# Feed-forward weight staging: split weight tiles kept in DRAM for later blocks, a new split of the weight buffers, higher priority for the PSUM reads of the seven-product path, and the next block's activations left in SBUF during block 0

A Trainium2 kernel in Tile, reviewed for correctness before it was run.

## The reference

~~~python
import math
import jax, jax.numpy as jnp
from jax import lax
import numpy as np
D_MODEL = 1024
BATCH = 1
SEQ = 2048
DEPTH = 1
DN_HEADS = 4
DN_HEAD_DIM = 128
DN_WIDTH = DN_HEADS * DN_HEAD_DIM
DN_QKV_WIDTH = 3 * DN_WIDTH
DN_CONV = 4
DN_CHUNK = 64
SWA_HEADS = 8
SWA_KV_HEADS = 2
SWA_HEAD_DIM = 64
SWA_GROUP = SWA_HEADS // SWA_KV_HEADS
SWA_WIDTH = SWA_HEADS * SWA_HEAD_DIM
SWA_KV_WIDTH = SWA_KV_HEADS * SWA_HEAD_DIM
WINDOW = 128
SWA_BLOCK = 128
REL_BUCKETS = 32
REL_MAX_DIST = 128
N_BRANCHES = 2
D_FF = ((8 * D_MODEL // 3 + 255) // 256) * 256
D_IN = DN_QKV_WIDTH + DN_WIDTH + 2 * DN_HEADS + SWA_WIDTH + 2 * SWA_KV_WIDTH + N_BRANCHES * D_MODEL
EPS = 1e-6
kernel_name = "hybrid_gdn_swa_gated_merge"
def rms_norm(x, gain):
    xf = x.astype(jnp.float32)
    y = xf * lax.rsqrt(jnp.mean(xf * xf, axis=-1, keepdims=True) + EPS)
    return (y * gain.astype(jnp.float32)).astype(x.dtype)
def l2_norm(x):
    xf = x.astype(jnp.float32)
    return xf * lax.rsqrt(jnp.sum(xf * xf, axis=-1, keepdims=True) + EPS)
def causal_dwconv(x, w):
    k = w.shape[0]
    return lax.conv_general_dilated(
        x, w[:, None, :], window_strides=(1,), padding=((k - 1, 0),),
        dimension_numbers=("NWC", "WIO", "NWC"), feature_group_count=x.shape[-1])
def chunk_gated_delta_rule(q, k, v, g, beta):
    B, S, H, DK = q.shape
    DV = v.shape[-1]
    C = DN_CHUNK
    NC = S // C
    q = q * (DK ** -0.5)
    def to_chunks(t):
        return t.reshape(B, NC, C, H, t.shape[-1]).transpose(0, 3, 1, 2, 4)
    qc, kc, vc = to_chunks(q), to_chunks(k), to_chunks(v)
    gc = jnp.cumsum(g.reshape(B, NC, C, H).transpose(0, 3, 1, 2), axis=-1)
    bc = beta.reshape(B, NC, C, H).transpose(0, 3, 1, 2)[..., None]
    k_beta = kc * bc
    v_beta = vc * bc
    idx = jnp.arange(C)
    lower_incl = idx[:, None] >= idx[None, :]
    strict_lower = idx[:, None] > idx[None, :]
    decay = jnp.exp(jnp.where(lower_incl, gc[..., :, None] - gc[..., None, :], -jnp.inf))
    a_mat = jnp.where(strict_lower, jnp.einsum("bhncd,bhnsd->bhncs", k_beta, kc) * decay, 0.0)
    lhs = a_mat + jnp.eye(C, dtype=a_mat.dtype)
    rhs = jnp.concatenate([v_beta, k_beta * jnp.exp(gc)[..., None]], axis=-1)
    sol = lax.linalg.triangular_solve(lhs, rhs, left_side=True, lower=True, unit_diagonal=True)
    u, w = sol[..., :DV], sol[..., DV:]
    qk = jnp.einsum("bhncd,bhnsd->bhncs", qc, kc) * decay
    def step(state, inp):
        q_i, k_i, u_i, w_i, g_i, qk_i = inp
        v_new = u_i - jnp.einsum("bhck,bhkv->bhcv", w_i, state)
        o_i = (jnp.einsum("bhck,bhkv->bhcv", q_i * jnp.exp(g_i)[..., None], state)
               + jnp.einsum("bhcs,bhsv->bhcv", qk_i, v_new))
        g_last = g_i[..., -1]
        k_dec = k_i * jnp.exp(g_last[..., None] - g_i)[..., None]
        state = state * jnp.exp(g_last)[..., None, None] + jnp.einsum("bhck,bhcv->bhkv", k_dec, v_new)
        return state, o_i
    xs = tuple(jnp.moveaxis(t, 2, 0) for t in (qc, kc, u, w, gc, qk))
    state0 = jnp.zeros((B, H, DK, DV), jnp.float32)
    _, o = lax.scan(step, state0, xs)
    return o.transpose(1, 0, 3, 2, 4).reshape(B, S, H, DV)
def gated_deltanet_branch(qkv, z, b_raw, a_raw, conv_w, a_log, dt_bias, out_gain):
    B, S, _ = qkv.shape
    qkv = jax.nn.silu(causal_dwconv(qkv, conv_w))
    q, k, v = jnp.split(qkv, 3, axis=-1)
    q = l2_norm(q.reshape(B, S, DN_HEADS, DN_HEAD_DIM))
    k = l2_norm(k.reshape(B, S, DN_HEADS, DN_HEAD_DIM))
    v = v.reshape(B, S, DN_HEADS, DN_HEAD_DIM).astype(jnp.float32)
    beta = jax.nn.sigmoid(b_raw.astype(jnp.float32))
    g = -jnp.exp(a_log.astype(jnp.float32)) * jax.nn.softplus(a_raw.astype(jnp.float32) + dt_bias.astype(jnp.float32))
    o = chunk_gated_delta_rule(q, k, v, g, beta)
    o = rms_norm(o, out_gain) * jax.nn.silu(z.reshape(B, S, DN_HEADS, DN_HEAD_DIM).astype(jnp.float32))
    return o.reshape(B, S, DN_WIDTH).astype(qkv.dtype)
def t5_causal_bucket(dist):
    n = jnp.maximum(dist, 0)
    max_exact = REL_BUCKETS // 2
    nf = jnp.maximum(n, 1).astype(jnp.float32)
    large = max_exact + (jnp.log(nf / max_exact) / math.log(REL_MAX_DIST / max_exact)
                         * (REL_BUCKETS - max_exact)).astype(jnp.int32)
    large = jnp.minimum(large, REL_BUCKETS - 1)
    return jnp.where(n < max_exact, n, large)
def sliding_window_branch(q, k, v, q_gain, k_gain, sinks, rel_bias):
    B, S, _ = q.shape
    NB = S // SWA_BLOCK
    q = rms_norm(q.reshape(B, S, SWA_HEADS, SWA_HEAD_DIM), q_gain)
    k = rms_norm(k.reshape(B, S, SWA_KV_HEADS, SWA_HEAD_DIM), k_gain)
    v = v.reshape(B, S, SWA_KV_HEADS, SWA_HEAD_DIM)
    qb = q.reshape(B, NB, SWA_BLOCK, SWA_KV_HEADS, SWA_GROUP, SWA_HEAD_DIM).astype(jnp.float32)
    def band(t):
        tp = jnp.pad(t, ((0, 0), (SWA_BLOCK, 0), (0, 0), (0, 0)))
        tp = tp.reshape(B, NB + 1, SWA_BLOCK, SWA_KV_HEADS, SWA_HEAD_DIM)
        return jnp.concatenate([tp[:, :-1], tp[:, 1:]], axis=2).astype(jnp.float32)
    kb, vb = band(k), band(v)
    logits = jnp.einsum("bnqkgd,bnskd->bnkgqs", qb, kb) * (SWA_HEAD_DIM ** -0.5)
    qi = jnp.arange(SWA_BLOCK)[:, None]
    kj = jnp.arange(2 * SWA_BLOCK)[None, :]
    dist = SWA_BLOCK + qi - kj
    in_window = (dist >= 0) & (dist < WINDOW)
    key_pos = (jnp.arange(NB)[:, None] - 1) * SWA_BLOCK + jnp.arange(2 * SWA_BLOCK)[None, :]
    mask = in_window[None, :, :] & (key_pos >= 0)[:, None, :]
    bias = rel_bias.astype(jnp.float32)[t5_causal_bucket(dist)]
    bias = bias.transpose(2, 0, 1).reshape(SWA_KV_HEADS, SWA_GROUP, SWA_BLOCK, 2 * SWA_BLOCK)
    logits = jnp.where(mask[None, :, None, None], logits + bias, -jnp.inf)
    sink = sinks.astype(jnp.float32).reshape(SWA_KV_HEADS, SWA_GROUP)[None, None, :, :, None, None]
    m = jnp.maximum(jnp.max(logits, axis=-1, keepdims=True), sink)
    p = jnp.exp(logits - m)
    denom = jnp.sum(p, axis=-1, keepdims=True) + jnp.exp(sink - m)
    out = jnp.einsum("bnkgqs,bnskd->bnqkgd", p / denom, vb)
    return out.reshape(B, S, SWA_WIDTH).astype(q.dtype)
def split_combined(p):
    sizes = (DN_QKV_WIDTH, DN_WIDTH, DN_HEADS, DN_HEADS, SWA_WIDTH, SWA_KV_WIDTH, SWA_KV_WIDTH,
             N_BRANCHES * D_MODEL)
    return jnp.split(p, np.cumsum(sizes)[:-1].tolist(), axis=-1)
def setup_inputs(seed: int = 0) -> dict:
    key = jax.random.key(seed)
    ks = jax.random.split(key, 20)
    f32 = jnp.float32
    L = DEPTH
    def nrm(k, shape, scale):
        return jax.random.normal(k, shape, f32) * scale
    dt = jnp.exp(jax.random.uniform(ks[5], (L, DN_HEADS), f32, math.log(1e-3), math.log(1e-1)))
    return {
        "x": nrm(ks[0], (BATCH, SEQ, D_MODEL), 1.0),
        "attn_norm": 1.0 + nrm(ks[1], (L, D_MODEL), 0.02),
        "w_in": nrm(ks[2], (L, D_MODEL, D_IN), D_MODEL ** -0.5),
        "dn_conv": nrm(ks[3], (L, DN_CONV, DN_QKV_WIDTH), DN_CONV ** -0.5),
        "dn_a_log": jnp.log(jax.random.uniform(ks[4], (L, DN_HEADS), f32, 1.0, 16.0)),
        "dn_dt_bias": dt + jnp.log(-jnp.expm1(-dt)),
        "dn_out_norm": 1.0 + nrm(ks[6], (L, DN_HEAD_DIM), 0.02),
        "swa_q_norm": 1.0 + nrm(ks[7], (L, SWA_HEAD_DIM), 0.02),
        "swa_k_norm": 1.0 + nrm(ks[8], (L, SWA_HEAD_DIM), 0.02),
        "swa_sinks": nrm(ks[9], (L, SWA_HEADS), 0.5),
        "rel_bias": nrm(ks[10], (REL_BUCKETS, SWA_HEADS), 0.1),
        "w_branch_dn": nrm(ks[11], (L, DN_WIDTH, D_MODEL), DN_WIDTH ** -0.5),
        "w_branch_swa": nrm(ks[12], (L, SWA_WIDTH, D_MODEL), SWA_WIDTH ** -0.5),
        "w_out": nrm(ks[13], (L, D_MODEL, D_MODEL), D_MODEL ** -0.5),
        "ffn_norm": 1.0 + nrm(ks[14], (L, D_MODEL), 0.02),
        "w_gate": nrm(ks[15], (L, D_MODEL, D_FF), D_MODEL ** -0.5),
        "w_up": nrm(ks[16], (L, D_MODEL, D_FF), D_MODEL ** -0.5),
        "w_down": nrm(ks[17], (L, D_FF, D_MODEL), D_FF ** -0.5),
    }
def reference(x, attn_norm, w_in, dn_conv, dn_a_log, dn_dt_bias, dn_out_norm, swa_q_norm,
              swa_k_norm, swa_sinks, rel_bias, w_branch_dn, w_branch_swa, w_out, ffn_norm,
              w_gate, w_up, w_down):
    B, S, _ = x.shape
    for l in range(DEPTH):
        h = rms_norm(x, attn_norm[l])
        proj = h @ w_in[l]
        dn_qkv, dn_z, dn_b, dn_a, sq, sk, sv, gate_raw = split_combined(proj)
        y_dn = gated_deltanet_branch(dn_qkv, dn_z, dn_b, dn_a, dn_conv[l], dn_a_log[l],
                                     dn_dt_bias[l], dn_out_norm[l])
        y_swa = sliding_window_branch(sq, sk, sv, swa_q_norm[l], swa_k_norm[l], swa_sinks[l], rel_bias)
        gates = jax.nn.sigmoid(gate_raw.astype(jnp.float32)).astype(x.dtype)
        gates = gates.reshape(B, S, N_BRANCHES, D_MODEL)
        merged = gates[:, :, 0] * (y_dn @ w_branch_dn[l]) + gates[:, :, 1] * (y_swa @ w_branch_swa[l])
        x = x + merged @ w_out[l]
        h2 = rms_norm(x, ffn_norm[l])
        x = x + (jax.nn.silu(h2 @ w_gate[l]) * (h2 @ w_up[l])) @ w_down[l]
    return x
_drawn_inputs = setup_inputs
def setup_inputs(seed=0):
    import zlib
    import numpy as np
    out = dict(_drawn_inputs(seed))
    spreads = {}
    factors = {'attn_norm': 4.384,
     'dn_out_norm': 8.0,
     'swa_q_norm': 8.0,
     'swa_k_norm': 8.0,
     'swa_sinks': 200.0,
     'rel_bias': 24.277,
     'ffn_norm': 13.859}
    for name, (base, spread) in spreads.items():
        noise = np.random.default_rng([zlib.crc32(name.encode()), seed]).standard_normal(out[name].shape)
        drawn = base * np.exp(spread * noise) if base else spread * noise
        out[name] = __import__('jax').numpy.asarray(drawn.astype(out[name].dtype))
    for name, factor in factors.items():
        out[name] = (out[name] * factor).astype(out[name].dtype)
    return out
~~~

## The kernel before

This version passed the check below.

Parts that the change does not touch are left out, as marked.

~~~python
from contextlib import ExitStack
import numpy as np
import concourse.bass as bass
import concourse.tile as tile
from concourse import mybir
from concourse._compat import with_exitstack
F32 = mybir.dt.float32
F32R = mybir.dt.float32r
I32 = mybir.dt.int32
AF = mybir.ActivationFunctionType
ALU = mybir.AluOpType
AX = mybir.AxisListType
P = 128
S = 2048
D = 1024
KT = D // P
TB = 512
NT = TB // P
NB = S // TB
NH = 4
NQ = 8
DH = 64
DFF = 2816
NF = DFF // P
FSPLIT = (4, 4, 4, 4, 6)
NU = 60
ND = 6
WR = 8
WB = 5
PLAIN = 2
PSUB = 2
LANES = 2
GATES_AT = 2
PRIO = 300
HOP = 220
SLACK = 30
EPS = 1e-6
NEG = -1e30
C_ID, C_SL, C_U, C_BS, C_M16, C_M32, C_BLK = range(7)
C_I16 = 7 * P
NCST = 7 * P + 16
PARS = (KT, KT, 48, 1, 2, 2 * NH, NQ)
KEYS = (
    [("dn", h, ty) for h in range(NH) for ty in range(4)] + [("sq", u) for u in range(4)]
    + [("g", m, a) for m in range(KT) for a in range(2)] + [("br", a, j) for a in range(2) for j in range(KT // 2)]
    + [("wo", hf, u) for hf in range(2) for u in range(4)]
    + [("up", f, a) for f in range(NF) for a in range(2)]
    + [("down", part, hf, u) for part in range(len(FSPLIT)) for hf in range(2) for u in range(FSPLIT[part] // 2)])
UNITS = {k: i for i, k in enumerate(KEYS)}
class Estimate:
    def __init__(self):
        self.now = 0.0
        self.done = 0.0
        self.free = {}
        self.ready = {}
        self.banks = {}
        self.seq = 0
    def bank(self):
        return min(self.banks.values())[1] + HOP if len(self.banks) == 8 else 0.0
    def note(self, eng, name, args, kw):
        aps = [(k, a) for k, a in list(enumerate(args)) + list(kw.items()) if hasattr(a, "tensor")]
        outs = [a for k, a in aps if k in ("out", "accum_out", 0) and (k or "out" not in kw)]
        ins = [a for k, a in aps if not any(a is o for o in outs)]
        n = max(int(np.prod([d[1] for d in list(a.ap)[1:]])) for _, a in aps)
        start = max([self.now, self.free.get(eng, 0.0)] + [self.ready.get(a.tensor.name, 0.0) + HOP for a in ins])
        if eng == "tensor":
            n = int(np.prod([d[1] for d in list(outs[0].ap)[1:]]))
            f32 = any(a.dtype == F32 for a in ins)
            end = start + max(n / 2.4 * (1 if not f32 else 2 if name == "transpose" else 4), 107 if f32 or n > 64 else 53)
            self.now = end
        else:
            end = start + {"vector": 70 + n / 0.96, "scalar": 160 + n / 1.4, "gpsimd": 100 + n * 2.2}[eng]
            self.free[eng] = end
            self.done = max(self.done, end)
        for a in outs:
            self.ready[a.tensor.name] = end
        for a in outs + ins:
            if a.tensor.name in self.banks or eng == "tensor" and a is outs[0]:
                self.seq += 1
                self.banks[a.tensor.name] = (self.seq, end)
                if len(self.banks) > 8:
                    self.banks.pop(min(self.banks, key=lambda k: self.banks[k][0]))
class Noted:
    def __init__(self, obj, est, name=None):
        self.obj, self.est, self.name = obj, est, name
    def __getattr__(self, k):
        f = getattr(self.obj, k)
        if self.name is None:
            return Noted(f, self.est, k) if k in ("vector", "scalar", "gpsimd", "tensor") else f
        if k == "dma_start":
            return f
# ... lines 92 to 96 left out
class Emitter:
    def __init__(self, ctx, tc, ins, out, nblocks):
# ... lines 99 to 103 left out
        pool = lambda name, bufs, **kw: ctx.enter_context(tc.tile_pool(name=name, bufs=bufs, **kw))
        self.cp = pool("const", 1)
        self.tp = pool("tiny", 2)
        self.wp = pool("w", 3)
        self.up = pool("u", NU)
        self.dp = pool("d", ND)
        self.bp = pool("b", 1)
        self.kp = pool("kept", 1, space=bass.MemoryType.DRAM)
        self.kept = {}
        self.nkept = 0
        self.unstored = []
        self.pacc = pool("acc", 8, space=bass.MemoryType.PSUM)
        self.nsub = 0
    def u(self, shape, dt=F32, name="u"):
        return self.up.tile([P] + list(shape), dt, name=name, tag="u")
    def d(self, shape, dt=F32, name="d"):
        return self.dp.tile([P] + list(shape), dt, name=name, tag="d")
    def pair(self, name):
        return [self.u([TB], F32R, name=name) for _ in range(2)]
    def tiny(self, shape, name, bufs=2):
        return self.tp.tile([P] + list(shape), F32, name=name, tag=name, bufs=bufs)
    def acc(self):
        return self.pacc.tile([P, TB], F32, name="acc", tag="acc")
    def aux(self):
        return self.pacc.tile([P, TB], F32, name="aux", tag="acc")
    def load_raw(self, src, n=TB):
        raw = self.wp.tile([P, 528], F32, name="wraw", tag="wraw", bufs=WR)
        self.raw.sync.dma_start(out=raw[:, :n], in_=src)
        return raw[:, :n]
    def either(self):
        self.nsub += 1
        return self.raw.vector if self.nsub > 6 and self.nsub % PSUB else self.raw.gpsimd
    def split_raw(self, r, n=TB):
        t = self.wp.tile([P, 2, 528], F32R, name="whl", tag="whl", bufs=WB)
# ... lines 138 to 141 left out
    def keep(self, t, shape):
        d = self.kp.tile([P] + shape, F32, name="wk", tag="wk%d" % self.nkept)
        self.nkept += 1
        self.unstored.append((d, t))
        return d
    def store_kept(self):
        for d, t in self.unstored:
            self.raw.sync.dma_start(out=d, in_=t)
        self.unstored = []
    def load_kept(self, d, n=TB):
        t = self.wp.tile([P, 2, 528], F32R, name="whl", tag="whl", bufs=WB)
        self.raw.sync.dma_start(out=t[:, :, :n].bitcast(F32), in_=d)
        return t
    def weights(self, key, a):
        n = (a * 264 if key[0] == "skv" else 1024) // 2
        h = a // 2
        src = self.w_skv[key[1]] if key[0] == "skv" else self.w_all[UNITS[key]]
        hl = []
        if key in self.kept:
            self.store_kept()
            ts = [self.load_kept(d, n) for d in self.kept[key]]
        else:
            raws = [self.load_raw(src[:, j * n:(j + 1) * n], n) for j in range(2)]
            self.store_kept()
            ts = [self.split_raw(r, n) for r in raws]
            if self.nblocks > 1:
                self.kept[key] = [self.keep(t[:, :, :n].bitcast(F32), [2, n]) for t in ts]
        for t in ts:
            hl.append([t[:, e, :n].rearrange("p (a m) -> p a m", a=h) for e in range(2)])
        return lambda k: (hl[k // h][0][:, k % h], hl[k // h][1][:, k % h])
    def quad(self, keys, m, h):
        return self.w_all[UNITS[keys[m]]][:, h * TB:(h + 1) * TB]
    def four(self, keys):
        v, gp = self.raw.vector, self.raw.gpsimd
        got = {n: self.load_raw(self.quad(keys, m, h))
               for n, m, h in (("A11", 0, 0), ("A12", 0, 1), ("A21", 1, 0), ("A22", 1, 1))}
        self.store_kept()
        def group(m):
            hl = [[t[:, e, :TB].rearrange("p (a m) -> p a m", a=4) for e in range(2)]
                  for t in [self.split_raw(got["A%d%d" % (m + 1, h + 1)]) for h in range(2)]]
            return lambda k: (hl[k // 4][0][:, k % 4], hl[k // 4][1][:, k % 4])
        def sums():
            kept = self.kept[keys] = {}
            for n, x, y, op, eng in (("S1", "A21", "A22", ALU.add, v), ("S2", "S1", "A11", ALU.subtract, v),
                                     ("S3", "A11", "A21", ALU.subtract, gp), ("S4", "A12", "S2", ALU.subtract, gp)):
                got[n] = self.u([TB], name="ws")
                eng.tensor_tensor(out=got[n], in0=got[x], in1=got[y], op=op)
                kept[n] = self.keep(got[n], [TB])
        return group, sums
    def seven(self, keys):
        own = {"A11": (0, 0), "A12": (0, 1), "A22": (1, 1)}
        self.store_kept()
        def of(name):
            t = self.split_raw(self.load_raw(self.quad(keys, *own[name]) if name in own else self.kept[keys][name]))
            return [t[:, e, :TB].rearrange("p (a m) -> p a m", a=4) for e in range(2)]
        return of
    def product(self, ps, w, H, operand, start=True):
        mm = self.nc.tensor.matmul
        for k in range(4):
            hi, lo = H[k][operand]
            for i, (l, r) in enumerate(((w[0], hi), (w[0], lo), (w[1], hi))):
                mm(ps, l[:, k], r, start=start and k == 0 and i == 0, stop=k == 3 and i == 2, skip_group_check=not start)
            yield 0
    def mm3(self, ps, lh, ll, rh, rl, first, last):
        mm = self.nc.tensor.matmul
        mm(ps, lh, rh, start=first, stop=False)
        mm(ps, lh, rl, start=False, stop=False)
        mm(ps, ll, rh, start=False, stop=last)
    def chan_gemm(self, ps, w, acts, k0=0):
        n = len(acts)
        for k, a in enumerate(acts):
            self.mm3(ps, *w(k0 + k), a[0], a[1], k == 0, k == n - 1)
            yield 0
    def tok_mm(self, ps, a, ts, wk, first, last):
        mm = self.nc.tensor.matmul
        mm(ps, a[0][:, ts], wk[0], start=first, stop=False)
        mm(ps, a[1][:, ts], wk[0], start=False, stop=False)
        mm(ps, a[0][:, ts], wk[1], start=False, stop=last)
    def spawn(self, gen):
        self.sides.append([gen, self.est.now])
    def drive(self, dense):
        est = self.est
        est.now = 0.0
        while True:
            side = next((x for x in self.sides if x[1] <= est.now), None)
            if side is not None and est.bank() > est.now:
                side = None
            if side is None and dense is not None:
                step = next(dense, 1)
                if step == 1:
                    dense = None
                elif callable(step):
                    while not step():
                        self.side_step(min(self.sides, key=lambda x: x[1]))
                continue
            if side is None:
                if not self.sides:
                    return
                side = min(self.sides, key=lambda x: x[1])
            self.side_step(side)
    def side_step(self, side):
        est = self.est
        est.now = max(est.now, side[1], est.bank())
        est.done = 0.0
        with self.tc.high_priority(PRIO):
            step = next(side[0], self)
        if step is self:
            self.sides.remove(side)
        elif isinstance(step, (int, float)):
            side[1] = est.now + step
        else:
            side[1] = (est.done if step is None else max(est.ready[t.tensor.name] for t in step)) + HOP + SLACK
    def rsqrt(self, y, x, t):
        v = self.nc.vector
# ... lines 256 to 262 left out
    def setup(self):
        nc, cp = self.nc, self.cp
        self.x0 = [self.load_tile(0, nc.sync)]
        self.c = cp.tile([P, NCST + sum(PARS)], F32, name="cst_sb")
        nc.sync.dma_start(out=self.c, in_=self.cst)
        for t in range(1, NT):
            self.x0.append(self.load_tile(t, nc.sync))
        self.ccar = cp.tile([P, 12, 3], F32, name="ccar")
        nc.vector.memset(self.ccar, 0.0)
        self.state = cp.tile([P, NH, P], F32, name="state")
# ... lines 273 to 278 left out
        self.blk = cp.tile([P, P], F32R, name="blk")
        self.slr = cp.tile([P, P], F32R, name="slr")
# ... lines 281 to 284 left out
        self.qg = cp.tile([P, 1], F32, name="qg")
        self.nea = cp.tile([P, NH], F32, name="nea")
        self.kcar = cp.tile([P, 2, 2, P], F32R, name="kcar")
        self.vcar = cp.tile([P, P], F32, name="vcar")
        self.bias = cp.tile([P, NQ, 2 * P], F32, name="bias")
# ... lines 290 to 298 left out
    def band_bias(self):
# ... lines 300 to 312 left out
        kept = self.kp.tile([8, 384], F32, name="kept", tag="kept")
        nc.scalar.dma_start(out=kept, in_=tab[0:8, :])
        bt = [self.u([2, 2 * P], name="bt") for _ in range(4)]
        for i in range(4):
            rows = bass.AP(tensor=kept.tensor, offset=kept.offset + i * 768, ap=[[1, P], [384, 2], [1, 2 * P]])
            nc.scalar.dma_start(out=bt[i], in_=rows)
        yield 0
# ... lines 320 to 326 left out
    def norm_stats(self, xs, xns, nm, single=False):
        nc, v = self.nc, self.nc.vector
        st = self.tiny([4, NT], nm)
        for ts in [slice(t, t + 1) for t in range(NT)] if single else [slice(0, NT)]:
            for t in range(NT)[ts]:
                for hf in range(2):
# ... lines 333 to 340 left out
    def norm_T(self, xns, gain, hs):
        nc = self.nc
        for k in range(KT):
# ... lines 344 to 349 left out
            nc.vector.scalar_tensor_tensor(out=h[1], in0=ps, scalar=g, in1=h[0], op0=ALU.mult, op1=ALU.subtract)
            hs.append(h)
            yield 0
    def norm_S(self, xns, gain, H, hs):
        nc, v, gp = self.nc, self.nc.vector, self.nc.gpsimd
        fs, hl = {}, {}
        def turned(kk):
            ps = self.aux()
# ... lines 358 to 360 left out
            ff, g = f.rearrange("p a n -> p (a n)"), gain[:, kk:kk + 1]
            if hs is None:
                nc.scalar.activation(ff, ps, AF.Copy, scale=g)
                return
            hl[kk] = h = self.pair("h")
            nc.scalar.activation(h[0], ps, AF.Copy, scale=g)
            v.scalar_tensor_tensor(out=h[1], in0=ps, scalar=g, in1=h[0], op0=ALU.mult, op1=ALU.subtract)
            if kk % 2:
                nc.scalar.activation(ff, ps, AF.Copy, scale=g)
            else:
                v.tensor_scalar(out=ff, in0=ps, scalar1=g, scalar2=None, op0=ALU.mult)
        def split(src, eng):
# ... lines 373 to 375 left out
            return hi, lo
        if hs is not None:
            for kk in range(KT):
                turned(kk)
                hs.append(hl[kk])
                yield 0
        for k in range(4):
            for kk in (k, k + 4) if hs is None else ():
                turned(kk)
                yield 0
# ... lines 386 to 391 left out
            v.tensor_tensor(out=tb[:, 1], in0=b21, in1=ta[:, 1], op=ALU.subtract)
            if hs is None:
                one = self.u([2, 256], F32R, name="hb")
                nc.scalar.activation(one[:, 0], b11, AF.Copy)
                v.tensor_tensor(out=one[:, 1], in0=b11, in1=one[:, 0], op=ALU.subtract)
                o = {"B11": (one[:, 0], one[:, 1])}
                two = split(f2, v)
            else:
                o = {"B11": tuple(e[:, 0:256] for e in hl[k])}
                two = [e.rearrange("p (a n) -> p a n", a=2) for e in hl[k + 4]]
            for names, (hi, lo) in ((("B21", "B22"), two), (("T1", "T2"), split(ta, v)), (("T3", "T4"), split(tb, gp))):
                for i, n in enumerate(names):
                    o[n] = (hi[:, i], lo[:, i])
            H.append(o)
            yield 0
    def load_tile(self, t, eng):
# ... lines 408 to 411 left out
    def load_x(self, b, xs, wait):
        for t in range(NT):
            xs.append(self.load_tile(b * NT + t, self.nc.scalar))
            yield wait
    def norm1(self, b, hs):
        xs = [] if b else self.x0
        if b:
            yield from self.load_x(b, xs, 2500)
# ... lines 420 to 422 left out
        yield
        if not b:
            self.derived()
    def norm2(self, b, x1, H, hs):
# ... lines 427 to 429 left out
        if b == 0:
            yield from self.norm_T(xns, self.g2, hs)
        else:
            yield from self.norm_S(xns, self.g2, H, hs if b + 1 == self.nblocks else None)
        yield
    def skv(self, b, hs):
        nc, v = self.nc, self.nc.vector
        r = type("R", (), {})()
        r.ready = r.scales = False
        accs = [self.acc() for _ in range(NT)]
        for half in range(2):
            w = self.weights(("skv", half), 4)
            for j in range(2):
                for t in range(NT):
                    for k in range(2 * j, 2 * j + 2):
                        self.tok_mm(accs[t][:, 0:264], hs[half * 4 + k], slice(t * P, (t + 1) * P), w(k),
                                    half == 0 and k == 0, half == 1 and k == 3)
                        yield 0
        self.kvn = r
        self.spawn(self.skv_post(r, accs))
        yield 0
    def skv_post(self, r, accs):
# ... lines 452 to 467 left out
        for a in range(2):
            kn = self.u([NT, 2, DH], name="kn")
            rs = st[:, 1].rearrange("p (t a) -> p t a", a=2)[:, :, a].unsqueeze(2).broadcast_to([P, NT, DH])
            for d in range(2):
                v.tensor_tensor(out=kn[:, :, d], in0=kr[:, :, a], in1=rs, op=ALU.mult)
            kns.append(kn)
        yield
        r.kth, r.ktl = [], []
        for a in range(2):
# ... lines 477 to 481 left out
            v.tensor_tensor(out=kl, in0=ps, in1=kh, op=ALU.subtract)
            r.kth.append(kh)
            r.ktl.append(kl)
            yield 0
        r.ready = True
        N16 = [P, NT, NH]
        be = self.tiny([NT, NH], "be")
# ... lines 489 to 520 left out
        gs = self.tp.tile([P, 2, NH, NT], F32R, name="gs", tag="gs")
# ... lines 522 to 563 left out
    def swa_tile(self, b, t, kv, qn, ys):
# ... lines 565 to 577 left out
        blocks = [1] if first else [0, 1]
        cs = slice(P, 2 * P) if first else slice(0, 2 * P)
        Ls, sts, pts = [[], []], [], []
        for a in range(2):
            st = self.tiny([4, 4], "ast", bufs=4)
            sts.append(st)
            for e in range(2):
                ps = self.aux().rearrange("p (h k) -> p h k", h=2)
                L = self.u([2, 2 * P], name="L")
                Ls[a].append(L)
                for i in range(2):
                    for ks, kh, kl in self.keys(b, kv, t, a):
                        o = ps[:, i, ks]
                        q = qT[e][:, a * 2 + i]
# ... lines 592 to 604 left out
            for h in range(4):
                L = Ls[a][h % 2][:, h // 2, cs]
                nc.scalar.activation(L, L, AF.Exp, bias=nm[:, h:h + 1], accum_out=den[:, h:h + 1])
            v.tensor_tensor(out=den, in0=den, in1=es, op=ALU.add)
            v.reciprocal(out=den, in_=den)
            if not first:
                for L in Ls[a]:
                    v.tensor_tensor(out=L[:, :, P:], in0=L[:, :, 0:P], in1=L[:, :, P:], op=ALU.add)
            for h in range(4):
                L = Ls[a][h % 2][:, h // 2, P:]
                if h % 2:
                    nc.scalar.activation(L, L, AF.Copy, scale=den[:, h:h + 1])
                else:
                    v.tensor_scalar(out=L, in0=L, scalar1=den[:, h:h + 1], scalar2=None, op0=ALU.mult)
            yield None if a else 0
        for a in range(2):
            ps = self.aux()
# ... lines 622 to 626 left out
            for kb in blocks:
                pT[kb] = self.u([4, P], name="pT")
                m = (self.sl, self.um)[kb]
                gp.tensor_tensor(out=pT[kb], in0=both, in1=m.unsqueeze(1).broadcast_to([P, 4, P]), op=ALU.mult)
            pts.append(pT)
            yield None if a else 0
        ps = self.aux()
        for kb in blocks:
            for a in range(2):
                vv = self.vcar if (kb == 0 and t == 0) else kv.vt[:, t - 1 + kb]
                nc.tensor.matmul(ps[a * 64:(a + 1) * 64], vv[:, a * DH:(a + 1) * DH], pts[a][kb].rearrange("p h q -> p (h q)"),
                                 start=kb == blocks[0], stop=kb == 1)
        for g in range(4):
            (nc.scalar.copy if g % 2 else v.tensor_copy)(out=ys[g][:, t * P:(t + 1) * P], in_=ps[:, g * P:(g + 1) * P])
        yield 0
    def keys(self, b, kv, t, a):
        if t:
            ks = slice((t - 1) * P, (t + 1) * P)
            return [(slice(0, 2 * P), kv.kth[a][:, ks], kv.ktl[a][:, ks])]
        own = (slice(P, 2 * P), kv.kth[a][:, 0:P], kv.ktl[a][:, 0:P])
        return ([(slice(0, P), self.kcar[:, 0, a], self.kcar[:, 1, a])] if b else []) + [own]
    def dn_proj(self, hs, hd):
        r = type("R", (), {})()
        self.dn[hd] = r
        r.st = self.tiny([10, NT], "dst", bufs=6)
        r.s2, r.gz, r.ready = [], None, False
        for ty in range(3):
            w = self.weights(("dn", hd, ty), 8)
            ps = self.acc()
            yield from self.chan_gemm(ps, w, hs)
            self.spawn(self.dn_post(r, hd, ty, ps))
            yield 0
    def dn_post(self, r, hd, ty, ps):
# ... lines 660 to 674 left out
        if ty < 2:
            r.s2.append(cv)
        yield
        ps = self.aux()
# ... lines 679 to 698 left out
        if ty == 2:
            r.vb = self.u([NT, P], name="vb")
            v.tensor_tensor(out=r.vb, in0=pv, in1=st[:, 4].unsqueeze(2).broadcast_to([P, NT, P]), op=ALU.mult)
            r.ready = True
        yield 0
    def dn_z(self, hs, hd):
# ... lines 705 to 712 left out
    def dn_cores(self, dn, ys, lane):
        for hd in range(lane, NH, LANES):
            while hd not in dn or not dn[hd].ready:
                yield 500
            yield from self.dn_core(hd, dn[hd], ys)
    def dn_core(self, hd, r, ys):
# ... lines 719 to 735 left out
        B = self.u([NT, P], name="B")
        QE = self.u([NT, P], name="QE")
# ... lines 738 to 754 left out
        bch = self.tp.tile([P, 2, NT, 16], F32R, name="bch", tag="bch")
# ... lines 756 to 758 left out
        for q in range(2):
            e = self.bp.tile([P, NT, 15, 15], F32R, name="be", tag="be", bufs=2)
            (gp, v)[q].tensor_tensor(out=e, in0=bch[:, q, :, 1:].unsqueeze(2).broadcast_to([P, NT, 15, 15]),
                                     in1=self.i16[:, 0:15].unsqueeze(1).unsqueeze(3).broadcast_to([P, NT, 15, 15]),
                                     op=ALU.mult)
            be.append(e)
        for c in range(NT):
            decayed(QE, pss[1], c)
        bls = []
        for lev in range(2):
            bl = self.u([NT, P], name="bl")
            gp.tensor_tensor(out=bl, in0=B, in1=bc4(self.mlev[lev]), op=ALU.mult)
            bls.append(bl)
        yield be
        bb = self.bp.tile([P, NT, 15, 15], F32, name="bb", tag="bb", bufs=1)
# ... lines 774 to 784 left out
        R = self.u([NT, P], name="R")
# ... lines 786 to 790 left out
        for lev in range(2):
# ... lines 792 to 794 left out
            T = self.u([NT, P], name="T")
# ... lines 796 to 800 left out
            W = self.u([NT, P], name="W")
# ... lines 802 to 813 left out
        T = self.u([NT, 64], name="T")
# ... lines 815 to 819 left out
        W = self.u([NT, 64], name="W")
# ... lines 821 to 827 left out
        O = self.u([NT, P], name="O")
        S_ = self.state[:, hd]
        for c in range(NT):
# ... lines 831 to 840 left out
            w = self.tp.tile([P, P], F32, name="wv", tag="wv", bufs=4)
# ... lines 842 to 858 left out
        yield
        while r.gz is None:
            yield 1000
        ps = self.aux()
# ... lines 863 to 868 left out
    def gates(self, hs, m):
        nc = self.nc
        G = [self.u([TB], name="G") for _ in range(2)]
# ... lines 872 to 877 left out
    def branch(self, ysw, m):
        G = self.G[m]
# ... lines 880 to 884 left out
    def merge(self, ydn, m):
        nc, v = self.nc, self.nc.vector
        G = self.G.pop(m)
        if m % 2 == 0:
            self.wbr = self.weights(("br", 0, m // 2), 8)
        ps = self.acc()
        yield from self.chan_gemm(ps, self.wbr, ydn, k0=4 * (m % 2))
        v.scalar_tensor_tensor(out=G[0], in0=G[0], scalar=1.0, in1=ps, op0=ALU.add, op1=ALU.mult)
        v.tensor_tensor(out=G[0], in0=G[0], in1=G[1], op=ALU.add)
        mt = self.pair("mt")
        nc.scalar.activation(mt[0], G[0], AF.Copy, scale=0.5)
        v.scalar_tensor_tensor(out=mt[1], in0=G[0], scalar=0.5, in1=mt[0], op0=ALU.mult, op1=ALU.subtract)
        self.mt[m] = mt
    def tok_gemm(self, key, acts, consume):
        n = len(acts)
        for half in range(2):
            accs = [self.acc() for _ in range(NT)]
            for u in range(n // 2):
                w = self.weights(key + (half, u), 2)
                for t in range(NT):
                    for k in range(2):
                        self.tok_mm(accs[t], acts[u * 2 + k], slice(t * P, (t + 1) * P), w(k),
                                    u == 0 and k == 0, u == n // 2 - 1 and k == 1)
                        yield 0
            for t in range(NT):
                consume(half, t, accs[t])
    def ffn_up(self, b, H, hs, f):
        keys = (("up", f, 0), ("up", f, 1))
        if b == 0:
            group, sums = self.four(keys)
        elif b + 1 == self.nblocks and f < PLAIN:
            group, sums = lambda m: self.raw_weights(keys[m]), lambda: None
        else:
            return self.ffn_seven(H, keys)
        return self.ffn_eight(hs, group, sums)
    def raw_weights(self, key):
        hl = [[t[:, e, :TB].rearrange("p (a m) -> p a m", a=4) for e in range(2)]
              for t in [self.split_raw(self.load_raw(self.w_all[UNITS[key]][:, h * TB:(h + 1) * TB])) for h in range(2)]]
        return lambda k: (hl[k // 4][0][:, k % 4], hl[k // 4][1][:, k % 4])
    def ffn_eight(self, hs, group, sums):
        nc, v = self.nc, self.nc.vector
        yield lambda: len(hs) == KT
        w = group(0)
        pg = self.acc()
        yield from self.chan_gemm(pg, w, hs)
        th = self.u([TB], name="th")
        nc.scalar.activation(th, pg, AF.Tanh, scale=0.5)
        v.scalar_tensor_tensor(out=th, in0=th, scalar=1.0, in1=pg, op0=ALU.add, op1=ALU.mult)
        w = group(1)
        sums()
        pu = self.acc()
        yield from self.chan_gemm(pu, w, hs)
        v.tensor_tensor(out=th, in0=th, in1=pu, op=ALU.mult)
        return self.ffn_act(th)
    def ffn_act(self, th):
        a = self.pair("a")
        self.nc.scalar.activation(a[0], th, AF.Copy, scale=0.5)
        self.nc.vector.scalar_tensor_tensor(out=a[1], in0=th, scalar=0.5, in1=a[0], op0=ALU.mult, op1=ALU.subtract)
        return a
    def ffn_seven(self, H, keys):
        nc, v, gp = self.nc, self.nc.vector, self.nc.gpsimd
        yield lambda: len(H) == 4
        w = self.seven(keys)
        half = (slice(0, 256), slice(256, 512))
        bank = lambda: self.acc()[:, 0:256]
        Y = bank()
        yield from self.product(Y, w("S2"), H, "T2")
        c = self.u([2, 256], name="pc")
        nc.scalar.activation(c[:, 1], Y, AF.Copy)
        G = bank()
        yield from self.product(G, w("A11"), H, "B11")
        nc.scalar.activation(c[:, 0], G, AF.Copy)
        U = self.u([2, 256], name="pu")
        gp.tensor_tensor(out=U[:, 0], in0=c[:, 0], in1=c[:, 1], op=ALU.add)
        Z = bank()
        yield from self.product(Z, w("S1"), H, "T1")
        yield from self.product(Y, w("S3"), H, "T3", start=False)
        v.tensor_tensor(out=U[:, 1], in0=c[:, 0], in1=Y, op=ALU.add)
        th = self.u([TB], name="th")
        up = self.u([TB], name="up")
        v.tensor_tensor(out=up[:, half[1]], in0=U[:, 1], in1=Z, op=ALU.add)
        yield from self.product(G, w("A12"), H, "B21", start=False)
        nc.scalar.activation(th[:, half[0]], G, AF.Tanh, scale=0.5)
        v.scalar_tensor_tensor(out=th[:, half[0]], in0=th[:, half[0]], scalar=1.0, in1=G, op0=ALU.add, op1=ALU.mult)
        yield from self.product(Y, w("A22"), H, "T4", start=False)
        v.tensor_tensor(out=up[:, half[0]], in0=c[:, 0], in1=Y, op=ALU.add)
        yield from self.product(Z, w("S4"), H, "B22", start=False)
        v.tensor_tensor(out=U[:, 0], in0=U[:, 0], in1=Z, op=ALU.add)
        nc.scalar.activation(th[:, half[1]], U[:, 0], AF.Tanh, scale=0.5)
        v.scalar_tensor_tensor(out=th[:, half[1]], in0=th[:, half[1]], scalar=1.0, in1=U[:, 0], op0=ALU.add, op1=ALU.mult)
        v.tensor_tensor(out=th, in0=th, in1=up, op=ALU.mult)
        return self.ffn_act(th)
    def split(self, f, name="sp"):
        hl = self.pair(name)
        self.nc.scalar.activation(hl[0], f, AF.Copy)
        self.nc.vector.tensor_tensor(out=hl[1], in0=f, in1=hl[0], op=ALU.subtract)
        return hl
    def window_start(self, b, hs):
        yield lambda: len(hs) == KT
        yield from self.skv(b, hs)
        yield from self.sq(b, hs)
        if b:
            self.put = []
            for k, h in enumerate(hs):
                self.put.append([])
                for e in range(2):
                    d = self.kp.tile([P, TB], F32, name="hk", tag="hk%d_%d" % (k, e))
                    nc = self.raw
                    nc.scalar.dma_start(out=d, in_=h[e].bitcast(F32))
                    self.put[-1].append(d)
            hs.clear()
    def refill(self, hs):
        for d in self.put:
            h = self.pair("h")
            for e in range(2):
                self.raw.scalar.dma_start(out=h[e].bitcast(F32), in_=d[e])
            hs.append(h)
            yield 1500
    def mixer(self, b, hs):
        self.dn, self.G, self.mt = {}, {}, {}
        kv = self.kv = self.kvn
        ydn = {}
        yield lambda: kv.scales and len(hs) == KT
        yield from self.dn_proj(hs, 0)
        for lane in range(LANES):
            self.spawn(self.dn_cores(self.dn, ydn, lane))
        yield 0
        yield from self.dn_proj(hs, 1)
        yield from self.dn_z(hs, 0)
        m = 0
        for hd in range(2, NH):
            for _ in range(GATES_AT):
                yield from self.gates(hs, m)
                m += 1
            yield from self.dn_proj(hs, hd)
            yield from self.dn_z(hs, hd - 1)
        yield from self.dn_z(hs, NH - 1)
        ysw = None
        while m < KT or ysw is None:
            if m == KT:
                yield lambda: self.swa_done
            if self.swa_done and ysw is None and m >= KT - 1:
                ysw = [self.split(f) for f in self.yswn]
                del self.yswn
# ... lines 1029 to 1034 left out
        if b + 1 < self.nblocks:
            nxt = []
            self.spawn(self.norm1(b + 1, nxt))
        else:
            nxt = None
        yield lambda: len(ydn) == NH
# ... lines 1041 to 1044 left out
    def program(self):
        nc, v = self.nc, self.nc.vector
        hs = []
        self.bias_ready = False
        self.spawn(self.norm1(0, hs))
        self.spawn(self.band_bias())
        yield from self.window_start(0, hs)
        for b in range(self.nblocks):
            hs = yield from self.mixer(b, hs)
            more = b + 1 < self.nblocks
            x1 = []
            self.spawn(self.load_x(b, x1, 4000))
            yield lambda: len(x1) == NT
            def addx(half, t, ps):
                v.tensor_tensor(out=x1[t][half], in0=x1[t][half], in1=ps, op=ALU.add)
            yield from self.tok_gemm(("wo",), [self.mt.pop(m) for m in range(KT)], addx)
            h2, h4 = [], []
            self.spawn(self.norm2(b, x1, h4, h2))
            if more:
                yield from self.window_start(b + 1, hs)
            f = 0
            for part, nf in enumerate(FSPLIT):
                acts = []
                for _ in range(nf):
                    acts.append((yield from self.ffn_up(b, h4, h2, f)))
                    f += 1
                last = part == len(FSPLIT) - 1
                if last and more:
                    h2.clear()
                    h4.clear()
                    self.spawn(self.refill(hs))
                def addf(half, t, ps):
                    addx(half, t, ps)
                    if last:
                        r = slice(b * TB + t * P, b * TB + (t + 1) * P)
                        nc.scalar.dma_start(out=self.out[r, half * TB:(half + 1) * TB], in_=x1[t][half])
                yield from self.tok_gemm(("down", part), acts, addf)
@with_exitstack
def layer(ctx: ExitStack, tc: tile.TileContext, ins, out, nblocks=NB):
    e = Emitter(ctx, tc, ins, out, nblocks)
    e.setup()
    with tc.manual_schedule(engines={mybir.EngineType.PE}):
        e.sides = []
        e.drive(e.program())
def shape_consts():
    j = np.arange(P)[:, None]
    i = np.arange(P)[None, :]
    blk = (i // 16) == (j // 16)
    mats = [i == j, j > i, j <= i, blk & (j < i)]
    for b in (16, 32):
        mats.append((i // (2 * b) == j // (2 * b)) & ((j // b) % 2 == 0) & ((i // b) % 2 == 1))
    mats.append(blk)
    cst = np.concatenate([m.astype(np.float32) for m in mats] + [(j % 16 == np.arange(16)[None, :]).astype(np.float32)], axis=1)
    flip = (i == P - 1 - j).astype(np.float32)
    dist = 255 - np.arange(384)
# ... lines 1100 to 1108 left out
def layout(inputs):
    g = {k: np.asarray(v) for k, v in inputs.items()}
    w = g["w_in"][0]
    def chan(mat, cols):
        return mat[:, cols].reshape(-1, P, len(cols)).transpose(1, 0, 2)
    def toks(mat, half, rows):
        m = mat[rows, half * 512:(half + 1) * 512]
        return m.reshape(-1, P, 512).transpose(1, 0, 2)
    rng = lambda a, n=P: np.arange(a, a + n)
# ... lines 1118 to 1122 left out
    def unit(kind, *i):
# ... lines 1124 to 1131 left out
        if kind == "wo":
            return toks(g["w_out"][0], i[0], rng(i[1] * 256, 256))
        if kind == "up":
            return chan((wg, wu)[i[1]], rng(i[0] * P))
        f0 = sum(FSPLIT[:i[0]]) + 2 * i[2]
# ... lines 1137 to 1150 left out
_ORDER = ["x", "w_skv", "w_all", "cst", "flip", "onehot", "rel_bias"]
def kernel(**inputs):
# ... lines 1153 to 1158 left out
    for name in _ORDER:
        a = np.ascontiguousarray(host[name])
        arrays[f"in_{name}"] = a
        args[name] = nc.dram_tensor(f"in_{name}", a.shape, mybir.dt.from_np(a.dtype), kind="ExternalInput").ap()
    out = nc.dram_tensor("out_0", (S, D), F32, kind="ExternalOutput").ap()
    with _tile.TileContext(nc) as tc:
        layer(tc, args, out)
    r = _run(nc, [arrays], core_ids=[0])
    return r.results[0]["out_0"].reshape(1, S, D)
~~~

## The change

The change removes repeated work from the feed-forward phase. Block 0 writes the already split hi/lo tiles of A11, and for the first twelve feature tiles also A12 and A22, to DRAM, so that later blocks load them ready for TensorE instead of loading and splitting again. The weight pools trade two raw buffers for one split buffer at the same SBUF cost, and four of the PSUM reads in `ffn_seven` get a higher scheduling priority. Block 0 holds only sixteen transposed activation tiles, so the next block's activations stay in SBUF there, and the spill and refill run only for later blocks, with the refill starting a little later.

~~~diff
--- before.py
+++ after.py
@@ -24,11 +24,13 @@
 NF = DFF // P
 FSPLIT = (4, 4, 4, 4, 6)
 NU = 60
 ND = 6
-WR = 8
-WB = 5
+WR = 6
+WB = 6
 PLAIN = 2
+BUSY = 12
+READS = 600
 PSUB = 2
 LANES = 2
 GATES_AT = 2
 PRIO = 300
@@ -170,19 +172,24 @@
             hl.append([t[:, e, :n].rearrange("p (a m) -> p a m", a=h) for e in range(2)])
         return lambda k: (hl[k // h][0][:, k % h], hl[k // h][1][:, k % h])
     def quad(self, keys, m, h):
         return self.w_all[UNITS[keys[m]]][:, h * TB:(h + 1) * TB]
-    def four(self, keys):
+    def four(self, keys, ready):
         v, gp = self.raw.vector, self.raw.gpsimd
         got = {n: self.load_raw(self.quad(keys, m, h))
                for n, m, h in (("A11", 0, 0), ("A12", 0, 1), ("A21", 1, 0), ("A22", 1, 1))}
         self.store_kept()
+        kept = self.kept[keys] = {}
         def group(m):
-            hl = [[t[:, e, :TB].rearrange("p (a m) -> p a m", a=4) for e in range(2)]
-                  for t in [self.split_raw(got["A%d%d" % (m + 1, h + 1)]) for h in range(2)]]
+            hl = []
+            for h in range(2):
+                n = "A%d%d" % (m + 1, h + 1)
+                t = self.split_raw(got[n])
+                if n in ready:
+                    kept[n] = self.keep(t[:, :, :TB].bitcast(F32), [2, TB])
+                hl.append([t[:, e, :TB].rearrange("p (a m) -> p a m", a=4) for e in range(2)])
             return lambda k: (hl[k // 4][0][:, k % 4], hl[k // 4][1][:, k % 4])
         def sums():
-            kept = self.kept[keys] = {}
             for n, x, y, op, eng in (("S1", "A21", "A22", ALU.add, v), ("S2", "S1", "A11", ALU.subtract, v),
                                      ("S3", "A11", "A21", ALU.subtract, gp), ("S4", "A12", "S2", ALU.subtract, gp)):
                 got[n] = self.u([TB], name="ws")
                 eng.tensor_tensor(out=got[n], in0=got[x], in1=got[y], op=op)
@@ -191,9 +198,13 @@
     def seven(self, keys):
         own = {"A11": (0, 0), "A12": (0, 1), "A22": (1, 1)}
         self.store_kept()
         def of(name):
-            t = self.split_raw(self.load_raw(self.quad(keys, *own[name]) if name in own else self.kept[keys][name]))
+            kept = self.kept[keys].get(name)
+            if name in own and kept is not None:
+                t = self.load_kept(kept)
+            else:
+                t = self.split_raw(self.load_raw(self.quad(keys, *own[name]) if name in own else kept))
             return [t[:, e, :TB].rearrange("p (a m) -> p a m", a=4) for e in range(2)]
         return of
     def product(self, ps, w, H, operand, start=True):
         mm = self.nc.tensor.matmul
@@ -910,9 +921,9 @@
                 consume(half, t, accs[t])
     def ffn_up(self, b, H, hs, f):
         keys = (("up", f, 0), ("up", f, 1))
         if b == 0:
-            group, sums = self.four(keys)
+            group, sums = self.four(keys, ("A11", "A12", "A22") if f < BUSY else ("A11",))
         elif b + 1 == self.nblocks and f < PLAIN:
             group, sums = lambda m: self.raw_weights(keys[m]), lambda: None
         else:
             return self.ffn_seven(H, keys)
@@ -949,21 +960,25 @@
         bank = lambda: self.acc()[:, 0:256]
         Y = bank()
         yield from self.product(Y, w("S2"), H, "T2")
         c = self.u([2, 256], name="pc")
-        nc.scalar.activation(c[:, 1], Y, AF.Copy)
+        with self.tc.high_priority(READS):
+            nc.scalar.activation(c[:, 1], Y, AF.Copy)
         G = bank()
         yield from self.product(G, w("A11"), H, "B11")
-        nc.scalar.activation(c[:, 0], G, AF.Copy)
+        with self.tc.high_priority(READS):
+            nc.scalar.activation(c[:, 0], G, AF.Copy)
         U = self.u([2, 256], name="pu")
         gp.tensor_tensor(out=U[:, 0], in0=c[:, 0], in1=c[:, 1], op=ALU.add)
         Z = bank()
         yield from self.product(Z, w("S1"), H, "T1")
         yield from self.product(Y, w("S3"), H, "T3", start=False)
-        v.tensor_tensor(out=U[:, 1], in0=c[:, 0], in1=Y, op=ALU.add)
+        with self.tc.high_priority(READS):
+            v.tensor_tensor(out=U[:, 1], in0=c[:, 0], in1=Y, op=ALU.add)
         th = self.u([TB], name="th")
         up = self.u([TB], name="up")
-        v.tensor_tensor(out=up[:, half[1]], in0=U[:, 1], in1=Z, op=ALU.add)
+        with self.tc.high_priority(READS):
+            v.tensor_tensor(out=up[:, half[1]], in0=U[:, 1], in1=Z, op=ALU.add)
         yield from self.product(G, w("A12"), H, "B21", start=False)
         nc.scalar.activation(th[:, half[0]], G, AF.Tanh, scale=0.5)
         v.scalar_tensor_tensor(out=th[:, half[0]], in0=th[:, half[0]], scalar=1.0, in1=G, op0=ALU.add, op1=ALU.mult)
         yield from self.product(Y, w("A22"), H, "T4", start=False)
@@ -982,9 +997,9 @@
     def window_start(self, b, hs):
         yield lambda: len(hs) == KT
         yield from self.skv(b, hs)
         yield from self.sq(b, hs)
-        if b:
+        if b > 1:
             self.put = []
             for k, h in enumerate(hs):
                 self.put.append([])
                 for e in range(2):
@@ -993,8 +1008,9 @@
                     nc.scalar.dma_start(out=d, in_=h[e].bitcast(F32))
                     self.put[-1].append(d)
             hs.clear()
     def refill(self, hs):
+        yield 6000
         for d in self.put:
             h = self.pair("h")
             for e in range(2):
                 self.raw.scalar.dma_start(out=h[e].bitcast(F32), in_=d[e])
@@ -1071,9 +1087,10 @@
                 last = part == len(FSPLIT) - 1
                 if last and more:
                     h2.clear()
                     h4.clear()
-                    self.spawn(self.refill(hs))
+                    if b:
+                        self.spawn(self.refill(hs))
                 def addf(half, t, ps):
                     addx(half, t, ps)
                     if last:
                         r = slice(b * TB + t * P, b * TB + (t + 1) * P)
~~~

## The check

The check is the build for the chip, then a run in the instruction-level simulator with its race detector on. The run must end, and the outputs must be finite and agree with the reference within bounds. The ways it can end:

A. it passes
B. a data race: two accesses to the same memory (SBUF, PSUM or DRAM) that nothing orders, a PSUM bank conflict among them
C. a semaphore race: a wait that different increments can meet, or an increment or clear that is not ordered with a wait and can change what the wait sees
D. deadlock or hang: instructions wait on each other for ever, whether the build finds the cycle, the simulator stops, or the run times out
E. NaN or inf turns up in an output or on the way
F. wrong values: finite, but they differ from the reference by more than the check allows
G. a read of memory that was never written or still holds another tile's data, or an access out of bounds
H. the build refuses the kernel: no space, an operand or instruction that the hardware rules do not allow, or a check of the builder such as low-precision accumulation
I. the chip stops the program with an error

## The review, before the run

**Pool u (60 slots): the place that deserves the least trust.** `if b > 1` leaves the 16 `hs` tiles of block 1 in SBUF throughout block 0's feed-forward. Before, they were spilled after `sq` and came back after `h2.clear()`.

Count for block 0, taking the hidden `load_tile` to use two u tiles per token tile:
- `h2` 16, `hs` 16 and `x1` 8 make 40. Once attention is done, `yswn` adds 4.
- The worst dense point is f = 21 in the six-tile part: `acts` 10, `th` 1, `ws` 4. The total is 59 of 60.
- At the last `a` pair, the final `chan_gemm(pu, w, hs)` has already been emitted, so the 16 `h2` tiles no longer count.
- At f = 20 the pair gives 40 + 4 + 10 + 1 + 4 = 59.

While the sliding-window side work runs, the keys and values add about 5, `ys` 4, `L` 4 and `qT` 2, plus waiting queries. With a few `acts` pairs this reaches about 60 or more if `ws` is counted. The four `ws` tiles need only a store on the sync queue, which depends on no later PE instruction, so they drain by themselves.

The unchanged middle blocks are the yardstick. `norm_S` leaves 7 tiles for each of four k, so H holds 28, and `c`, `U`, `th` and `up` add 4. Block 0 now has 32 + `th` against their 28 + 4, about one slot more, and each feature tile takes longer there. It is tight, and hidden lines prevent an exact count, but it is close to a load already known to build.

**Pool whl (6 slots).** In `four`, A11, A12 and A22 wait in `unstored` until the next `store_kept`, so one feature tile holds at most 4. The next `four` emits its loads and then `self.store_kept()` before `group(0)` splits anything. The next two splits have 2 free slots, and the later ones wait on stores that depend on nothing later. `weights` holds 2 pending plus 2 new. No cycle.

**Pool wraw (6 slots).** `four` holds 4 raws until `sums()`, and no other load is emitted in between. The next `four` can prefetch 2; its other two wait only for earlier splits and sums.

**SBUF size.** Before: 8·2112 + 5·4224 = 38016 bytes per partition. After: 6·2112 + 6·4224 = 38016. Equal.

**DRAM copies.** `keep(t[:, :, :TB].bitcast(F32), [2, TB])` matches `load_kept(kept)` with n = 512. Each copy has its own `wk%d` tag. All stores of block 0 are flushed by the following `four` or `weights`, well before block 1 reads. Tile orders the store against the load, and the same pattern already serves `weights`.

**Lookup in `seven`.** A name in `own` without a kept pair falls back to `quad`. S1 to S4 still go through `split_raw(load_raw(kept))`. For f ≥ 12 only A11 has a pair. Every `keys` entry is created in block 0, and S tiles of shape [TB] never reach `load_kept`.

**hs and refill pairing.** Program block 0 calls `window_start(1)`: no spill, no refill, and `hs` keeps length 8, so the mixer's wait passes. Blocks 1 and 2 call it with 2 and 3, so spill and `if b:` refill match. `yield 6000` plus 8·1500 ns is about 18 µs, inside the last down product. A late refill would only make the mixer wait.

**Priority.** `READS` contains no yield and changes only the preference among ready instructions. TensorE order is manual, and slots of one tag still go in code order. The PSUM reads of Y before `T4` and of Z before `B22` keep their tracked dependencies.

**Numerics.** The stored pairs are the same F32R bits, and block 1's activations merely skip a DRAM round trip. The Trainium skill's PSUM page says a matmul without `first_mm` adds where the bit is set; the `start=False` products and their banks are unchanged.

Chances: A 0.68, B 0.03, C 0.01, D 0.20, E 0.01, F 0.02, G 0.02, H 0.02, I 0.01.

Forecast: A

## The result

The version deadlocked.

~~~text
DeadlockException: Deadlock detected!
Tile rr_9850 (needed by I-9852, InstTensorCopy from kernel.py::95) is waiting for a slot of tag 'rr' (without tag= or offset=, a tile's tag is its name) of pool 'tiny' (bufs=2); all of that tag's slots are held by rr_8840, rr_9116.
Tile whl_5908 (needed by I-5909, InstActivation from kernel.py::141) is waiting for a slot of tag 'whl' (without tag= or offset=, a tile's tag is its name) of pool 'w' (bufs=6); all of that tag's slots are held by whl_5678, whl_5681, whl_5736, whl_5739, whl_5848, whl_5851.
Tile wraw_6147 (needed by I-6148, InstDMACopy from kernel.py::133) is waiting for a slot of tag 'wraw' (without tag= or offset=, a tile's tag is its name) of pool 'w' (bufs=6); all of that tag's slots are held by wraw_5902, wraw_5904, wraw_5964, wraw_5966, wraw_5968, wraw_5970.
Tile pT_5645 (needed by I-5646, InstTensorTensor from kernel.py::95) is waiting for a slot of tag 'u' of pool 'u' (bufs=60); all of that tag's slots are held by a_5136, a_5137, a_5329, a_5330, a_5471, a_5472, h_4103, h_4104, h_4112, h_4113, h_4121, h_4122, h_4191, h_4192, h_4204, h_4205, h_4213, h_4214, h_4222, h_4223, h_4231, h_4232, h_4788, h_4789, h_4797, h_4798, h_4806, h_4807, h_4815, h_4816, h_4824, h_4825, h_4833, h_4834, h_4842, h_4843, h_4851, h_4852, kt_4891, kt_4892, kt_4900, kt_4901, pT_5636, pT_5643, qr_5012, qr_5013, th_5589, vt_4724, x_4195, x_4196, x_4235, x_4236, x_4239, x_424 [cut]
If the tiles on a line above must be live at the same time, raise bufs= for their tag or give some of them another tag.
  line 1181, in kernel: with _tile.TileContext(nc) as tc:
~~~

## The repair

A later version passed the same check. Against the failing version:

~~~diff
--- before.py
+++ after.py
@@ -992,19 +992,19 @@
     def split(self, f, name="sp"):
         hl = self.pair(name)
         self.nc.scalar.activation(hl[0], f, AF.Copy)
         self.nc.vector.tensor_tensor(out=hl[1], in0=f, in1=hl[0], op=ALU.subtract)
         return hl
     def window_start(self, b, hs):
         yield lambda: len(hs) == KT
         yield from self.skv(b, hs)
         yield from self.sq(b, hs)
-        if b > 1:
+        if b > 0:
             self.put = []
             for k, h in enumerate(hs):
                 self.put.append([])
                 for e in range(2):
                     d = self.kp.tile([P, TB], F32, name="hk", tag="hk%d_%d" % (k, e))
                     nc = self.raw
                     nc.scalar.dma_start(out=d, in_=h[e].bitcast(F32))
                     self.put[-1].append(d)
             hs.clear()
@@ -1082,19 +1082,19 @@
             for part, nf in enumerate(FSPLIT):
                 acts = []
                 for _ in range(nf):
                     acts.append((yield from self.ffn_up(b, h4, h2, f)))
                     f += 1
                 last = part == len(FSPLIT) - 1
                 if last and more:
                     h2.clear()
                     h4.clear()
-                    if b:
+                    if True:
                         self.spawn(self.refill(hs))
                 def addf(half, t, ps):
                     addx(half, t, ps)
                     if last:
                         r = slice(b * TB + t * P, b * TB + (t + 1) * P)
                         nc.scalar.dma_start(out=self.out[r, half * TB:(half + 1) * TB], in_=x1[t][half])
                 yield from self.tok_gemm(("down", part), acts, addf)
 @with_exitstack
 def layer(ctx: ExitStack, tc: tile.TileContext, ins, out, nblocks=NB):
~~~

## Which parts matter

Each of these was run through the same check:

- only the part of the repair at lines 1001 to 1001 (from `if b > 1:`) of the failing version: was refused by the build ("ValueError: min() iterable argument is empty /   line 1182, in kernel: layer(tc, args, out) /   line 1105, in layer: e.drive(e.program())")

## Why

**What filled the pool.** `if b > 1:` in `window_start` stops the spill for b = 1, so block 1's transposed activations stay in pool `u` during block 0's feed-forward. They are eight pairs, sixteen of the sixty slots.

The tool's line for `u` shows this. It lists 32 `h` tiles: sixteen numbered 4103 to 4232 and sixteen numbered 4788 to 4852. Two full sets of eight pairs are block 1's `hs` and block 0's `h2`. Besides these it shows 6 `a`, 4 `kt`, 1 `vt`, 2 `qr`, 1 `th` and 2 `pT`, which makes 48.

The list is cut inside the sixth `x` name. Eight `x` tiles (`x1`, two per token tile) and four `ys` tiles would make 60. That completion is inferred; the six missing names are not printed.

**Who waits for whom.** The waiter is `pT_5645`, from `pT[kb] = self.u([4, P], name="pT")` in `swa_tile`. Every visible `u` holder has a lower number, so it stands earlier in code. What would free those holders stands later:
- `hs` is read by block 1's mixer.
- `h2` is read by the following `ffn_up` calls.
- The three `a` pairs are read by the part's `down` product, which follows its fourth feature tile.
- `x1` is read by the residual adds.
- `pT_5636` is read by an attention-value matmul emitted after `pT_5645`. `pT_5643` stands one instruction before the waiter; the message fits it being the staging tile `both`, which I-5646 itself reads, though the line that makes `both` is left out. On that reading `pT_5645` is the kb = 0 tile of a = 1, read by the second of the four matmuls, and `pT_5636`, the kb = 1 tile of a = 0, waits for the third.
- `th_5589` is freed by `ffn_act`. No fourth `a` pair is among the holders, and slots of a tag go in code order, so that pair is queued behind `pT_5645`.

TensorE keeps its emitted order under `tc.manual_schedule(engines={mybir.EngineType.PE})`. The attention-value matmul that reads `pT_5645` therefore blocks every later matmul, block 1's mixer included, and the `down` product cannot finish without the queued fourth pair. None of the releases can happen, and the wait is circular.

**The other three lines of the message.** Their tiles all have numbers above 5645, so they lie downstream. The six `whl` holders, 5678 to 5851, are weights split ahead for matmuls behind the blocked one. The `wraw` holders wait for further splits. `rr_9850` is later still; its exact link is in lines left out.

**The repair.** `if b > 0:` restores the spill for block 1, and `if True:` spawns the matching `refill` in block 0. With sixteen tiles gone, the same mix takes about 44 slots. This is a cure: it removes sixteen of the tiles that could not be released, and the checks stay as they were.

The two lines belong together. The first alone ended in `ValueError: min() iterable argument is empty`. With `hs.clear()` and no refill, the mixer's `len(hs) == KT` never becomes true, the side list runs empty, and `drive` calls `min(self.sides, ...)`. The second alone was not run; by the printed code it frees no slot and would read a `self.put` that block 0 never set.

`WR`, `WB`, `BUSY`, the kept split pairs, `READS` and `yield 6000` stay in the version that passed, so none of them had to go. The runs do not show whether they shifted the interleaving. They also do not show whether the spill change alone would deadlock on the earlier version.

## On a chip

The builder stops here, so no program reaches the chip. If the same slot assignment and TensorE order were issued with semaphores, the engines would wait on each other for ever; the Trainium skill's page on debugging hangs gives an unsatisfiable set of dependencies as a cause of kernel hangs, and the rest rests on the code and the tool's message.

## The review in hindsight

The review named the right buffer and the right line, `if b > 1`, as the place deserving least trust, yet chose A.

The wrong step was: "With a few `acts` pairs this reaches about 60 or more if `ws` is counted." It then let `ws` drain and treated the rest as fitting. That `ws` drains agrees with the message, which lists none. But the sum never included `pT`. The printed loops ask for one tile per `kb` and per `a`, so four when `blocks` is `[0, 1]`, each live until its own matmul after both loops.

With the review's own figures: 16 + 16 + 8 + 5 keys and values + 4 `ys` + 2 queries + 1 `th` + 6 for three `acts` pairs is 58. Four `pT` make 62, which exceeds 60 without any `ws`; two already fill the pool.

The second weak step was "it is close to a load already known to build". It had just found block 0 about one slot above the middle blocks. In a nearly full pool one slot can decide, and the middle blocks' peak with attention running was not counted either.

The findings on `whl`, `wraw` and SBUF size agree with the repaired version, which keeps those buffer counts. The `hs` and refill pairing it described is consistent in the printed code, though the repaired version pairs them differently.

## What to carry to other kernels

When a change keeps tiles resident that used to be spilled, recount the shared pool at the moment when dense work and side work overlap, and include every tile of the side routine that lives until its last matmul. With TensorE in fixed order, one side tile without a slot blocks every matmul behind the one that reads it, and can block with them the releases that would free the slot. A spill and its refill must be switched on the same trips: restoring only the spill here left the consumer waiting for a list that nothing filled.
